# A change to a kernel

A Trainium2 kernel in raw Bass. Each change is traced through the code before it is run; then its result is given, and at the end why.

## The inputs

From the reference program:

~~~python
D_MODEL = 1024
BATCH = 1
SEQ = 512
DEPTH = 1
CHUNK = 64
D_RNN = 1024
RNN_BLOCKS = 16
RNN_BLOCK_DIM = D_RNN // RNN_BLOCKS
CONV_WIDTH = 4
LRU_C = 8.0
N_HEADS = 16
N_KV_HEADS = 4
HEAD_DIM = 64
D_ATTN = N_HEADS * HEAD_DIM
D_KV = N_KV_HEADS * HEAD_DIM
IDX_HEADS = 8
IDX_DIM = 64
TOPK_MAX = 256
D_FF = 4 * D_MODEL
N_BRANCHES = 2
EPS = 1e-6
SPLITS = (D_RNN, D_RNN, D_ATTN, D_KV, D_KV, IDX_HEADS * IDX_DIM, IDX_DIM, IDX_HEADS, N_BRANCHES * D_MODEL)
D_IN = D_RNN + D_RNN + D_ATTN + D_KV + D_KV + IDX_HEADS * IDX_DIM + IDX_DIM + IDX_HEADS + N_BRANCHES * D_MODEL
MEM_LEN = 256
GLA_HEADS = 4
GLA_DK = 64
GLA_DV = 128
GLA_RANK = 16
GLA_TAU = 16.0
GLA_CHUNK = 64
SWA_HEADS = 8
SWA_KV_HEADS = 2
SWA_DH = 64
WINDOW = 128
REL_BUCKETS = 32
REL_MAX_DIST = 128
CROSS_HEADS = 4
CROSS_DH = D_MODEL // CROSS_HEADS
D_FF_2 = 2816
CONV_WIDTH_2 = 3
GLA_KW = GLA_HEADS * GLA_DK
GLA_VW = GLA_HEADS * GLA_DV
SWA_QW = SWA_HEADS * SWA_DH
SWA_KVW = SWA_KV_HEADS * SWA_DH
def setup_inputs(seed=0):
    out = dict(first_inputs(seed))
    for name, value in second_inputs(seed + 1).items():
        if name != "x":
            out[name + "_2"] = value
    return out
def setup_inputs(seed=0):
    import zlib
    import numpy as np
    out = dict(_drawn_inputs(seed))
    spreads = {}
    factors = {'norm1_w': 3.591,
     'rg_ba': 8.0,
     'rg_bx': 8.0,
     'q_norm_w': 8.0,
     'k_norm_w': 8.0,
     'idx_k_norm_w': 6.307,
     'gate_b': 8.0,
     'norm2_w': 2.814,
     'norm_mix_2': 4.761,
     'b_alpha_2': 3.636,
     'gla_gain_2': 8.0,
     'sinks_2': 45.048,
     'norm_cross_2': 8.0,
     'norm_mem_2': 8.0,
     'norm_ffn_2': 15.76,
     'conv_b_2': 32.405,
     'norm_final_2': 8.076}
    for name, (base, spread) in spreads.items():
        noise = np.random.default_rng([zlib.crc32(name.encode()), seed]).standard_normal(out[name].shape)
        drawn = base * np.exp(spread * noise) if base else spread * noise
        out[name] = __import__('jax').numpy.asarray(drawn.astype(out[name].dtype))
    for name, factor in factors.items():
        out[name] = (out[name] * factor).astype(out[name].dtype)
    return out
~~~

## The kernel

This version passes the check below. Parts that the changes do not touch are left out, as marked.

~~~python
from contextlib import ExitStack
import numpy as np
import concourse.bass as bass
from concourse import mybir
F32 = mybir.dt.float32
F32R = mybir.dt.float32r
BF16 = mybir.dt.bfloat16
I32 = mybir.dt.int32
ALU = mybir.AluOpType
ACT = mybir.ActivationFunctionType
AX = mybir.AxisListType.X
ds = bass.ds
P = 128
T = 512
D = 1024
KT = D // P
# ... lines 17 to 19 left out
SLOTS = 4
# ... lines 21 to 25 left out
J_RNN = 17
# ... lines 27 to 41 left out
NVEC = 0
for _name, _n in (("norm1", 8), ("conv_w", 32), ("conv_b", 8), ("ba", 8), ("bx", 8), ("lam", 8), ("qn", 1),
                  ("kn", 1), ("ikn", 1), ("gate_b", 16), ("norm2", 8), ("mix", 8), ("b_alpha", 2), ("gla", 1),
                  ("sinks", 8), ("cross", 8), ("mem", 8), ("ffn", 8), ("conv_w2", 132), ("conv_b2", 44),
                  ("final", 8)):
    VEC[_name] = NVEC
    NVEC += _n
# ... lines 49 to 54 stand in the diff
GELU_B = 0.044715
class Steps:
    def __init__(self, eng, sem):
        self.eng, self.sem, self.n, self.more = eng, sem, 0, 0
    def did(self, ins):
        ins.then_inc(self.sem, 1)
        self.n += 1
    def wait(self):
        self.eng.wait_ge(self.sem, self.more + self.n)
    def enter(self, i, per):
        self.more = self.more + i * per
        return self.n
    def leave(self, began, count, per, more):
        assert self.n - began == per, (self.n - began, per)
        self.n, self.more = began + per * count, more
def heads_of_tile(t):
    return (t, 4 + t) if t < 4 else (4 + t, 8 + t)
def build(nc, w_all, x_t, mem_t, vecs, consts, sel_c, rg_w, consts2, row_table, out):
    with ExitStack() as ctx:
        def sb(name, shape, dt=F32):
            return ctx.enter_context(nc.sbuf_tensor(name, shape, dt))
        def sem(name):
            return ctx.enter_context(nc.semaphore(name))
# ... lines 78 to 80 left out
        a_hi = sb("a_hi", [P, KT, T], F32R)
        a_lo = sb("a_lo", [P, KT, T], F32R)
        b_hi = sb("b_hi", [P, KT, T], F32R)
        b_lo = sb("b_lo", [P, KT, T], F32R)
        vec = sb("vec", [P, NVEC])
        cst = sb("cst", [P, 4 * P + 4])
        ident = cst[:, 0:P]
        unseen = cst[:, P:P + 64]
        masked = cst[:, P + 64:2 * P]
        halves = cst[:, 2 * P:2 * P + 2]
        ones2 = cst[:, 2 * P + 2:2 * P + 4]
# ... lines 92 to 98 stand in the diff
        acc = sb("acc", [P, T])
        row = acc
        rstd = sb("rstd", [P, T])
        arena = sb("arena", [P, 38, T])
        x = arena[:, 30:38, :]
        def tiles(i, n=1):
            return arena[:, i:i + n, :]
# ... lines 106 to 109 left out
        kz = tiles(20, 4)
        vz = tiles(24, 4).rearrange("p g (t c) -> p g t c", c=P)
# ... lines 112 to 120 left out
        gate = arena[:, 19, :]
        sg1 = tiles(20, 8)
        act_t = tiles(0, 2)
        act_s = tiles(2, 2)
        PAD = 8
        rx = [flat(tiles(32, 2))[:, 0:PAD + T], flat(tiles(34, 2))[:, 0:PAD + T]]
        rg = [arena[:, 0, :], arena[:, 1, :]]
        rc = [arena[:, 2, :], arena[:, 3, :]]
# ... lines 129 to 135 stand in the diff
        w_alpha = c2[:, 0:256]
        rel_rows = c2[:, 256:384]
        bucket = c2[:, 384:768]
        g_qd = tiles(19, 4)
        g_ki = tiles(23, 2)
        g_ke = tiles(25, 2).rearrange("p a b -> p (a b)").rearrange("p (t c) -> p t c", c=256)
        g_bc = tiles(27, 2)
        g_e = arena[:, 29, :]
        g_vt = [arena[:, i, :].rearrange("p (t c) -> p t c", c=P) for i in (27, 28, 29, 0)]
# ... lines 145 to 168 left out
        job_ps = [ctx.enter_context(nc.psum_tensor(f"job{i}", [P, T], F32)) for i in range(2)]
        s_ps = [ctx.enter_context(nc.psum_tensor(f"score{i}", [P, T], F32)) for i in range(3)]
        t_ps = [ctx.enter_context(nc.psum_tensor(f"turn{i}", [P, T], F32)) for i in range(2)]
        o_ps = ctx.enter_context(nc.psum_tensor("o", [P, T], F32))
        sums = o_ps[:, 0:P].rearrange("p (t c) -> p t c", c=32)
        raw_landed = [sem(f"raw_landed{i}") for i in range(SLOTS)]
        x_landed = [sem(f"x_landed{i}") for i in range(4)]
        SEMS = {}
        def s(name):
            if name not in SEMS:
                SEMS[name] = sem(name)
            return SEMS[name]
        def vcol(name, i=0, n=1):
            if isinstance(i, int):
                return vec[:, VEC[name] + i:VEC[name] + i + n]
            return vec[:, ds(i + VEC[name], n)]
        def at(t, i):
            return t[:, i, :] if isinstance(i, int) else flat(t[:, ds(i, 1), :])
        block = ctx.enter_context(nc.Block())
        stop = build.stop
        splits = {17: 22, J_END: J_END}.get(stop, stop + 3)
# ... lines 190 to 195 stand in the diff
                    sp.wait_ge(s("lo_ready"), i * SLOTS + (sl + 1 - SLOTS))
                    sp.dma_start(raw[:, sl], w_all[ds(i * SLOTS + sl, 1)].rearrange("a p c -> p (a c)")).then_inc(
                        raw_landed[sl], 16)
# ... lines 199 to 206 stand in the diff
                    nc.gpsimd.tensor_tensor(w_lo[:, sl], raw[:, sl], w_hi[:, sl].bitcast(F32),
                                            ALU.subtract).then_inc(s("lo_ready"), 1)
            with pool.Fori(0, splits // SLOTS) as i:
                rest(i, SLOTS)
            rest(splits // SLOTS, splits % SLOTS)
# ... lines 212 to 225 left out
        def _(pe):
            mm, tp = nc.tensor.matmul, nc.tensor.transpose
            def block_of(k, kts, hi, lo, n=T, last=7):
                sl, ps = k % SLOTS, job_ps[k % 2]
# ... lines 230 to 235 left out
            def open_job(k, m=0):
                pe.wait_ge(s("lo_ready"), 4 * m + (k + 1))
                if not (isinstance(m, int) and k + 4 * m < 2):
                    pe.wait_ge(s("job_taken"), 4 * m + (k - 1))
            def job(k, hi, lo, m=0, n=T, last=7, tiles_ready=None):
                open_job(k, m)
                if tiles_ready is None:
                    block_of(k, range(last + 1), hi, lo, n, last).then_inc(s("job_done"), 1)
                    return
                counts, base = tiles_ready
                for kt in range(last + 1):
                    pe.wait_ge(counts, base + kt + 1)
                    ins = block_of(k, [kt], hi, lo, n, last)
                ins.then_inc(s("job_done"), 1)
            def sum_stat(src, col, rhs):
                for t in range(QT):
                    ins = mm(sums[:, t, col:col + 2], src[:, t * P:t * P + P], rhs, start=True, stop=True)
                return ins
            def turn_stat(c):
                pe.wait_ge(s("st_inv"), c + 1)
                for t in range(QT):
# ... lines 257 to 263 stand in the diff
            def norm_spread(c):
# ... lines 265 to 272 stand in the diff
            job(J_IQ + 1, a_hi, a_lo)
            pe.wait_ge(s("qk_sq"), 1)
            sum_stat(sq[:, 0], 0, halves).then_inc(s("st_sum"), 1)
            job(J_IQ + 2, a_hi, a_lo)
            turn_stat(1)
            for t in range(QT):
                ins = tp(t_ps[1][:, t * P:t * P + P], p1[:, 0, t * P:t * P + P], ident)
# ... lines 280 to 282 left out
            spread(0, t_ps[0][:]).then_inc(s("qk_spread"), 1)
# ... lines 284 to 287 left out
            pe.wait_ge(s("job_taken"), 5)
# ... lines 289 to 294 left out
            job(J_V, a_hi, a_lo)
            job(J_V + 1, a_hi, a_lo)
            pe.wait_ge(s("qk_sq"), 2)
            sum_stat(sq[:, 1], 0, halves).then_inc(s("qk_sum"), 1)
            with pe.Fori(0, 2) as i:
                for k in range(4):
                    job(J_Q + k, a_hi, a_lo, m=i)
                    pe.wait_ge(s("qk_sq"), 4 * i + (k + 3))
                    for t in range(QT):
# ... lines 304 to 311 stand in the diff
                for t in range(QT):
# ... lines 313 to 324 stand in the diff
                for c in range(2):
                    ins = mm(s_ps[c][:], rgw[:, u, c * P:c * P + P], rc[u], start=True, stop=True)
                ins.then_inc(s("rnn_mm"), 1)
            def rnn_body(i, ahead):
                job(J_RNN + 2, a_hi, a_lo, m=i)
                job(J_RNN + 3, a_hi, a_lo, m=i)
                rnn_gates(0, i)
                if ahead:
                    job(J_RNN + 4, a_hi, a_lo, m=i)
# ... lines 334 to 342 left out
            def head(kvt, i, hh):
                u, half = hh // 2, hh % 2
                n, m0 = kvt * 8 + hh, i * 4
                k, m = J_MIX + n, i
                hi, lo = (a_hi, a_lo) if half == 0 else (b_hi, b_lo)
                def scores(qt, ps):
                    w = P * (qt + 1)
                    mm(ps[:, 0:w], identb[:], keep[:, qt, 0:w], start=True, stop=False)
                    mm(ps[:, 0:w], q_now[:, u, qt * P:qt * P + P], kz[:, 2 * kvt + half, 0:w],
                       start=False, stop=True).then_inc(s("att_mm"), 1)
                if half == 0:
                    pe.wait_ge(s("q_copied"), i * 2 + (kvt * 4 + u + 1))
# ... lines 355 to 360 stand in the diff
                scores(2, s_ps[2])
                block_of(k, range(3, 6), hi, lo)
                pe.wait_ge(s("att_prob"), m0 * 4 + (4 * n + 1))
                for kt in range(4):
                    ins = tp(t_ps[0][:, kt * P:kt * P + P], prob[:, 3, kt * P:kt * P + P], ident)
                ins.then_inc(s("att_turn"), 1)
                pe.wait_ge(s("att_prob"), m0 * 4 + (4 * n + 3))
                tp(t_ps[1][:, 0:P], prob[:, 0, 0:P], ident)
                for kt in range(2):
                    ins = tp(t_ps[1][:, P + kt * P:2 * P + kt * P], prob[:, 1, kt * P:kt * P + P], ident)
# ... lines 371 to 377 left out
                block_of(k, range(7, 8), hi, lo).then_inc(s("job_done"), 1)
# ... lines 379 to 416 left out
            if stop > 137:
# ... lines 418 to 426 left out
                pe.wait_ge(s("job_taken"), J_IN2 + 13)
                mm(s_ps[2][:, 0:384], rel_rows, bucket, start=True, stop=True).then_inc(s("rel_mm"), 1)
# ... lines 429 to 460 left out
                for h in range(4):
                    ps = (o_ps, s_ps[1])[h % 2]
# ... lines 463 to 473 left out
                for h in range(4):
# ... lines 475 to 478 left out
                    ins.then_inc(s("st_sum") if h == 3 else s("go_sum"), 1)
# ... lines 480 to 546 left out
            if stop > 172:
# ... lines 548 to 551 left out
                ins.then_inc(s("st_sum"), 1)
# ... lines 553 to 559 left out
                pe.wait_ge(s("job_taken"), J_OC)
# ... lines 561 to 619 left out
        def _(act):
            fn = nc.scalar.activation
            def split(k, m=0):
                sl = k % SLOTS
                act.wait_ge(raw_landed[sl], 16 * m + 16 * (k // SLOTS + 1))
                if not (isinstance(m, int) and k + 4 * m < SLOTS):
                    act.wait_ge(s("job_done"), 4 * m + (k - 3))
                fn(w_hi[:, sl], raw[:, sl], ACT.Copy).then_inc(s("hi_ready"), 1)
            def root(c):
                act.wait_ge(s("st_ms"), c + 1)
                fn(stat_cols(c), stat_cols(c), ACT.Sqrt).then_inc(s("st_root"), 1)
            def rows(c):
                act.wait_ge(s("st_turn"), c + 1)
                fn(row[:], s_ps[2][:], ACT.Copy).then_inc(s("st_row"), 1)
            def take_rstd(n, dst=None, w=T):
                act.wait_ge(s("norm_spread"), n)
                fn(rstd[:] if dst is None else dst, t_ps[0][:, 0:w], ACT.Copy).then_inc(s("rstd_ready"), 1)
            def square_tile(n, f, src):
                if 8 * n + f >= 2:
                    act.wait_ge(s("acc_done"), max(8 * n + f - 1, 1))
                fn(sq[:, f % 2, :], src, ACT.Square).then_inc(s("sq_ready"), 1)
            def prep(n, f, name, hi):
                square_tile(n, f, x[:, f, :])
                fn(hi[:, f, :], x[:, f, :], ACT.Copy, scale=vcol(name, f)).then_inc(s("xhi_ready"), 1)
            def load_x():
# ... lines 645 to 655 stand in the diff
            act.wait_ge(s("lam_step"), 2)
# ... lines 657 to 666 stand in the diff
            take_rstd(1)
            split(5)
            act.wait_ge(s("job_taken"), 1)
            act.wait_ge(s("acc_done"), 8)
            fn(sq[:, 0, :], p1[:, 0, :], ACT.Square).then_inc(s("qk_sq"), 1)
            split(6)
            root(1)
            rows(1)
            act.wait_ge(s("iw_turned"), 1)
            fn(iw, t_ps[1][:].rearrange("p (t c) -> p t c", c=P)[:, :, 64:72], ACT.Copy,
               scale=float((64 ** -0.5) * (8 ** -0.5))).then_inc(s("iw_ready"), 1)
# ... lines 678 to 682 left out
            for n in range(24):
# ... lines 684 to 687 left out
                fn(rel[:, n % 2, 0:P * (t + 1)], s_ps[n % 3][:, 0:P * (t + 1)], ACT.Relu).then_inc(s("idx_relu"), 1)
                if n == 12:
                    act.wait_ge(s("job_taken"), J_K + 1)
                    fn(sq[:, 1, :], p1[:, J_K, :], ACT.Square).then_inc(s("qk_sq"), 1)
            split(10)
            act.wait_ge(s("job_taken"), J_K + 2)
            fn(sq[:, 0, :], p1[:, J_K + 1, :], ACT.Square).then_inc(s("qk_sq"), 1)
            split(11)
            with act.Fori(0, 2) as i:
                for c in range(4):
                    split(J_Q + 3 + c, i)
# ... lines 699 to 712 stand in the diff
                def conv_head(u, i):
                    act.wait_ge(s("job_taken"), i * 4 + (J_RNN + 2 * u + 1))
                    f = i * 2 + u
                    fn(rc[u], rx[u][:, PAD:PAD + T], ACT.Identity, scale=vcol("conv_w", f + 24),
                       bias=vcol("conv_b", f)).then_inc(s("conv_head"), 1)
                def gelu_square(u, i):
                    act.wait_ge(s("job_taken"), i * 4 + (J_RNN + 2 * u + 2))
                    fn(sq[:, u, :], rg[u], ACT.Square).then_inc(s("gelu_sq"), 1)
                def rnn_decay(u, i):
                    f, n = i * 2 + u, i * 2 + (u + 1)
                    act.wait_ge(s("rnn_mm"), n)
                    fn(rr[u], s_ps[0][:], ACT.Tanh, scale=0.5, bias=half_ba_at(f)).then_inc(s("act_step"), 1)
                    fn(ri[u], s_ps[1][:], ACT.Tanh, scale=0.5, bias=half_bx_at(f)).then_inc(s("rnn_tanh"), 1)
                    act.wait_ge(s("rnn_tanh"), n)
                    fn(ra[u], rr[u], ACT.Exp, scale=half_lam_at(f), bias=half_lam_at(f)).then_inc(s("act_step"), 1)
                    fn(rr[u], rr[u], ACT.Tanh, scale=neg_half_lam_at(f), bias=neg_half_lam_at(f)).then_inc(
# ... lines 729 to 739 left out
                def rnn_pair(i, ahead):
                    act.dma_start(rgw, rg_w[ds(i * 2, 2)].rearrange("f p c -> p f c")).then_inc(
                        s("rgw_landed"), 16)
                    conv_head(0, i)
                    gelu_square(0, i)
                    split(J_RNN + 5, i)
                    conv_head(1, i)
                    split(J_RNN + 6, i)
                    gelu_square(1, i)
                    rnn_decay(0, i)
                    if ahead:
                        split(J_RNN + 7, i)
                    rnn_decay(1, i)
                    for u in range(2):
                        act.wait_ge(s("gelu_p"), i * 2 + (u + 1))
                        fn(sq[:, u, :], sq[:, u, :], ACT.Tanh).then_inc(s("gelu_tanh"), 1)
                    if ahead:
                        split(J_RNN + 8, i)
                    for u in range(2):
                        act.wait_ge(s("rnn_m"), i * 2 + (u + 1))
                        fn(rt[u], rt[u], ACT.Sqrt, scale=0.25).then_inc(s("rnn_root"), 1)
                    for u in range(2):
                        act.wait_ge(s("rnn_y"), i * 2 + (u + 1))
                        fn(at(b_hi, i * 2 + u), rc[u], ACT.Copy).then_inc(s("rhi_ready"), 1)
                with act.Fori(0, 3) as i:
                    rnn_pair(i, True)
# ... lines 766 to 772 stand in the diff
                        for u in range(2):
                            fn(q_now[:, u, :], at(q_raw, i * 2 + (kvt * 4 + u)), ACT.Copy).then_inc(s("q_copied"), 1)
                        for hh in range(4):
                            n, half, f = kvt * 8 + hh, hh % 2, i * 2 + (kvt * 4 + hh // 2)
                            split(J_MIX + n + 3, i)
                            for e, qt in enumerate((3, 1, 0, 2)):
                                w = P * (qt + 1)
                                ps = (s_ps[2], s_ps[1], s_ps[2], s_ps[0])[qt]
                                act.wait_ge(s("att_max"), i * 16 + (4 * n + e + 1))
                                fn(prob[:, qt, 0:w], ps[:, 0:w], ACT.Exp, bias=nmax[:, qt:qt + 1],
                                   accum_out=rsum[:, qt:qt + 1]).then_inc(s("att_exp"), 1)
                            for e, qt in enumerate((3, 2)):
# ... lines 785 to 787 left out
                                fn(prob_t[:, 0:qt + 1, qt * P:qt * P + P],
                                   t_ps[0][:, 0:P * (qt + 1)].rearrange("p (k c) -> p k c", c=P),
                                   ACT.Copy).then_inc(s("turn_act"), 1)
                            if half == 0:
                                act.wait_ge(s("job_taken"), i * 4 + (J_MIX + n + 1))
                                act.wait_ge(s("params_ready"), 1)
                                fn(gate, gate, ACT.Tanh, scale=0.5, bias=scol(48, f)).then_inc(s("gate_ready"), 1)
                            else:
                                act.wait_ge(s("att_pv"), i * 4 + (n + 2))
                                fn(at(arena, f + Y_ATT), o_ps[:], ACT.Copy).then_inc(s("att_out"), 1)
            if stop > 49:
# ... lines 799 to 801 left out
                with act.Fori(0, 2) as i:
                    for c in range(4):
                        split(J_G1 + 3 + c, i)
                        fn(at(b_hi, i * 4 + c), at(y_att, i * 4 + c), ACT.Copy).then_inc(s("yhi_ready"), 1)
                        act.wait_ge(s("job_taken"), i * 4 + (J_G1 + c + 1))
                        fn(at(sg1, i * 4 + c), at(sg1, i * 4 + c), ACT.Tanh, scale=0.5,
                           bias=scol(56, i * 4 + c)).then_inc(s("sg_ready"), 1)
                with act.Fori(0, 2) as i:
                    for c in range(4):
                        split(J_OA + 3 + c, i)
                        act.wait_ge(s("mix_ready"), i * 4 + (c + 1))
                        fn(at(a_hi, i * 4 + c), at(mix, i * 4 + c), ACT.Copy, scale=0.5).then_inc(s("mhi_ready"), 1)
                for f in range(8):
                    split(J_OUT + 3 + f)
                    act.wait_ge(s("job_taken"), J_OUT + f + 1)
                    prep(1, f, "norm2", b_hi)
            if stop > 73:
                def ff_hidden(c, g, i):
                    n = g * 8 + i * 4 + (c + 1)
                    act.wait_ge(s("job_taken"), g * 16 + i * 4 + (J_FF + c + 1))
                    fn(act_s[:, c % 2, :], act_t[:, c % 2, :], ACT.Square).then_inc(s("ff_sq"), 1)
                    fn(at(a_hi, i * 4 + c), act_t[:, c % 2, :], ACT.Square).then_inc(s("fhi_ready"), 1)
# ... lines 824 to 848 left out
                for f in range(8):
                    split(J_FF + 59 + f)
                    act.wait_ge(s("job_taken"), J_FF + 57 + f)
                    prep(2, f, "mix", b_hi)
            if stop > 137:
# ... lines 854 to 863 left out
                fn(row_sb[:, 0:384], s_ps[2][:, 0:384], ACT.Copy).then_inc(s("rel_row"), 1)
                act.wait_ge(s("rel_row"), 1)
                act.dma_start(row_table, row_sb[0:8, 0:384]).then_inc(s("row_stored"), 16)
                for c in range(2):
                    act.wait_ge(s("z_min"), c + 1)
                    fn(sq[:, c, :], s_ps[c][:], ACT.Abs, bias=vcol("b_alpha", c)).then_inc(s("gla_ln"), 1)
                act.wait_ge(s("gla_ln"), 2)
                for c in range(2):
                    fn(sq[:, c, :], sq[:, c, :], ACT.Exp, scale=-1.0).then_inc(s("gla_ln"), 1)
                act.wait_ge(s("gla_ln"), 4)
                for c in range(2):
                    fn(sq[:, c, :], sq[:, c, :], ACT.Ln, bias=1.0).then_inc(s("gla_ln"), 1)
                act.wait_ge(s("row_stored"), 16)
                for c in range(2):
# ... lines 878 to 880 left out
                    else:
                        act.wait_ge(s("g_end_ready"), 1)
                        fn(g_dec, g_end, ACT.Exp, scale=1 / 16).then_inc(s("gla_dec"), 1)
                    fn(g_e, g_bc[:, c, :], ACT.Exp, scale=1 / 16).then_inc(s("gla_exp"), 1)
                    fn(sq[:, 0, :], g_bc[:, c, :], ACT.Exp, scale=-1 / 16).then_inc(s("gla_exp"), 1)
                    act.wait_ge(s("gla_left"), c + 1)
                    fn(sq[:, 1, :], sq[:, 1, :], ACT.Exp, scale=1 / 16).then_inc(s("gla_exp"), 1)
                act.wait_ge(s("gk_end"), 2)
                for h in range(4):
                    act.wait_ge(s("gv_turned"), h + 1)
                    fn(g_vt[h], t_ps[h % 2][:].rearrange("p (t c) -> p t c", c=P), ACT.Copy).then_inc(
# ... lines 892 to 910 left out
            if stop > 156:
# ... lines 912 to 959 left out
                for f in range(8):
# ... lines 961 to 965 left out
                    fn(a_hi[:, f, 0:MEM], memx[:, f, :], ACT.Copy, scale=vcol("mem", f)).then_inc(s("memhi"), 1)
            if stop > 172:
# ... lines 968 to 977 left out
                for c in range(4):
                    act.wait_ge(s("cv_turned"), c + 1)
                    fn(c_v[:, :, 2 * c * P:(2 * c + 2) * P], t_ps[c % 2][:].rearrange("p (e c) -> p e c", c=2 * P),
                       ACT.Copy).then_inc(s("cv_ready"), 1)
# ... lines 982 to 989 left out
                for c in range(4):
                    for e in range(2):
                        act.wait_ge(s("cr_turn"), 2 * c + e + 1)
                        fn(c_pt[c % 2][:, e, :], t_ps[e][:], ACT.Copy).then_inc(s("cr_pt"), 1)
                    if c < 3:
                        cross_exp(c + 1)
                    for k in range(2):
                        act.wait_ge(s("cr_pv"), 2 * c + k + 1)
                        fn(a_hi[:, 2 * c + k, :], job_ps[k][:], ACT.Copy).then_inc(s("chi_ready"), 1)
                for f in range(8):
                    split(J_OC + 3 + f)
                    act.wait_ge(s("job_taken"), J_OC + f + 1)
                    prep(4, f, "ffn", b_hi)
            if stop > 196:
                def ff2_pair(p, job0, i, f, m):
                    for u in range(2):
                        act.wait_ge(s("job_taken"), i * 4 + (job0 + u + 1))
                        col = i * 2 + (22 * u + p)
                        fn(f_c[u], f_u[u][:, PAD:PAD + T], ACT.Identity, scale=vcol("conv_w2", col + 88),
                           bias=vcol("conv_b2", col)).then_inc(s("f_head"), 1)
# ... lines 1010 to 1012 left out
                    fn(at(a_hi, i * 2 + f), f_h, ACT.Copy).then_inc(s("hhi_ready"), 1)
                k, done = J_FF2, 0
                for gi, g in enumerate(FF2_GROUPS):
# ... lines 1016 to 1035 left out
                    else:
                        for f in range(8):
                            if k + 3 + f < J_END:
                                split(k + 3 + f)
                            act.wait_ge(s("job_taken"), k + f + 1)
# ... lines 1041 to 1050 left out
        def _(dve):
            v = nc.vector
            st = Steps(dve, s("dve_step"))
            did, settle = st.did, st.wait
            def stt(out_, a, sc, b, op0=ALU.mult, op1=ALU.mult):
                return v.scalar_tensor_tensor(out=out_, in0=a, scalar=sc, in1=b, op0=op0, op1=op1)
            def tt(out_, a, b, op):
                return v.tensor_tensor(out_, a, b, op)
# ... lines 1059 to 1064 left out
            def take(k, dst, m=0, w=T, by=None):
                done(k, m)
                tt(dst, job_ps[k % 2][:, 0:w], rstd[:] if by is None else by, ALU.mult).then_inc(s("job_taken"), 1)
            def inverse(c, parts):
                dve.wait_ge(s("st_sum"), c + 1)
# ... lines 1070 to 1078 left out
            def add_square(n, f):
                dve.wait_ge(s("sq_ready"), 8 * n + f + 1)
                if f == 0:
                    v.tensor_copy(acc[:], sq[:, 0, :]).then_inc(s("acc_done"), 1)
                else:
                    dve.wait_ge(s("acc_done"), 8 * n + f)
# ... lines 1085 to 1094 stand in the diff
            settle()
            did(tt(small[:, 8:16], small[:, 8:16], small[:, 0:8], ALU.add))
            settle()
            did(ts(half_lam, small[:, 8:16], -4.0))
            did(ts(neg_half_lam, small[:, 8:16], 4.0))
# ... lines 1100 to 1108 stand in the diff
            take(J_IK, p1[:, 0, :])
            take(J_IQ, p1[:, 1, :])
            take(J_IQ + 1, p1[:, 2, :])
            inverse(1, [(rbuf[:, :, 0:2], sums[:, :, 0:2], 1.0 / 64, EPS)])
            take(J_IQ + 2, p1[:, 3, :])
            dve.wait_ge(s("qk_spread"), 1)
            dve.wait_ge(s("job_taken"), 1)
            settle()
            stt(ikz[0:64, 0, :], p1[0:64, 0, :], vcol("ikn")[0:64], t_ps[0][0:64, :]).then_inc(s("ik_normed"), 1)
# ... lines 1118 to 1136 left out
            for c in range(8):
# ... lines 1138 to 1145 left out
                take(J_Q + c, p1[:, J_Q + c, :])
            settle()
            did(v.memset(keep[:, 0, 0:64], 0.0))
            did(v.tensor_copy(keep[:, 0, 64:P], masked))
            for t in (1, 2, 3):
                w = P * (t + 1)
                ins = ts(keep[:, t, 0:w], score[:, t - 1, 0:w], (UNSEEN + TAKEN) / 2, MASKED, ALU.is_gt, ALU.mult)
                if t < 3:
                    did(ins)
# ... lines 1155 to 1164 stand in the diff
                        ps[64:128, :]).then_inc(s("qk_normed"), 1)
                else:
                    q = p1[:, J_Q + n - 2, :]
                    stt(q, q, vcol("qn"), ps[:]).then_inc(s("qk_normed"), 1)
            if stop > 17:
                def conv_tail(u, i):
                    for j in range(3):
                        dve.wait_ge(s("conv_head"), i * 2 + (u + 1)) if j == 0 else settle()
                        ins = stt(rc[u], rx[u][:, PAD - 3 + j:PAD - 3 + j + T], vcol("conv_w", i * 2 + (u + 8 * j)),
                                  rc[u], ALU.mult, ALU.add)
# ... lines 1175 to 1196 stand in the diff
                        did(tt(rt[u], ra[u], ra[u], ALU.mult))
                        settle()
                        stt(rt[u], rt[u], 1.0, rr[u], ALU.add, ALU.mult).then_inc(s("rnn_m"), 1)
                        dve.wait_ge(s("conv_done"), n)
# ... lines 1201 to 1206 stand in the diff
                        dve.wait_ge(s("rnn_root"), n)
                        did(tt(ri[u], ri[u], rt[u], ALU.mult))
                        settle()
                        did(v.tensor_tensor_scan(rr[u], ra[u], ri[u], 0.0, ALU.mult, ALU.add))
                        settle()
                        stt(rc[u], sq[:, u, :], 0.5, rr[u]).then_inc(s("rnn_y"), 1)
                    for u in range(2):
                        n = i * 2 + (u + 1)
                        dve.wait_ge(s("rhi_ready"), n)
# ... lines 1216 to 1222 stand in the diff
                    with dve.Fori(0, 2) as i:
                        began = st.enter(i, 20)
                        for hh in range(4):
                            n, half, f = kvt * 8 + hh, hh % 2, i * 2 + (kvt * 4 + hh // 2)
                            order = (3, 1, 0, 2)
                            def row_max(e):
                                qt = order[e]
                                w, ps = P * (qt + 1), (s_ps[2], s_ps[1], s_ps[2], s_ps[0])[qt]
                                dve.wait_ge(s("att_mm"), i * 16 + (4 * n + e + 1))
                                v.tensor_reduce(nmax[:, qt:qt + 1], ps[:, 0:w], AX, ALU.max,
# ... lines 1233 to 1255 left out
                            else:
                                done(J_MIX + n, i)
                                dve.wait_ge(s("gate_ready"), i * 2 + (kvt * 4 + hh // 2 + 1))
                                stt(at(mix, f), gate, 1.0, job_ps[(J_MIX + n) % 2][:], ALU.add,
                                    ALU.mult).then_inc(s("job_taken"), 1)
                        st.leave(began, 2, 20, 0)
            if stop > 49:
                with dve.Fori(0, 2) as i:
                    for c in range(4):
                        take(J_G1 + c, at(sg1, i * 4 + c), m=i)
                        dve.wait_ge(s("yhi_ready"), i * 4 + (c + 1))
                        tt(at(b_lo, i * 4 + c), at(y_att, i * 4 + c), at(b_hi, i * 4 + c).bitcast(F32),
                           ALU.subtract).then_inc(s("ylo_ready"), 1)
                with dve.Fori(0, 2) as i:
                    began = st.enter(i, 0)
                    for c in range(4):
# ... lines 1272 to 1275 left out
                        stt(at(sg1, f), at(sg1, f), 1.0, job_ps[(J_OA + c) % 2][:], ALU.add, ALU.mult).then_inc(
                            s("job_taken"), 1)
                        dve.wait_ge(s("job_taken"), i * 4 + (J_OA + c + 1))
                        tt(at(mix, f), at(mix, f), at(sg1, f), ALU.add).then_inc(s("mix_ready"), 1)
                        dve.wait_ge(s("mhi_ready"), n)
                        stt(at(a_lo, f), at(mix, f), 0.5, at(a_hi, f).bitcast(F32), ALU.mult,
                            ALU.subtract).then_inc(s("mlo_ready"), 1)
                    st.leave(began, 2, 0, 0)
            def add_to_x(k, f):
                done(k)
                tt(x[:, f, :], x[:, f, :], job_ps[k % 2][:], ALU.add).then_inc(s("job_taken"), 1)
                dve.wait_ge(s("job_taken"), k + 1)
            if stop > 49:
                for f in range(8):
                    dve.wait_ge(x_landed[f // 2], 32)
                    add_to_x(J_OUT + f, f)
                    prep(1, f, "norm2", b_hi, b_lo)
            if stop > 73:
                def ff_hidden(c, g, i):
# ... lines 1295 to 1299 left out
                    stt(act_t[:, c % 2, :], job_ps[k % 2][:], 0.0, rstd[:], ALU.max, ALU.mult).then_inc(
                        s("job_taken"), 1)
                    dve.wait_ge(s("fhi_ready"), n)
                    tt(at(a_lo, i * 4 + c), act_s[:, c % 2, :], at(a_hi, i * 4 + c).bitcast(F32),
                       ALU.subtract).then_inc(s("flo_ready"), 1)
                def ff_down(c, g, i):
                    done(J_FF + 8 + c, g * 4 + i)
                    xf = at(x, i * 4 + c)
                    tt(xf, xf, job_ps[(J_FF + c) % 2][:], ALU.add).then_inc(s("job_taken"), 1)
# ... lines 1309 to 1328 left out
            if stop > 137:
# ... lines 1330 to 1339 left out
                for c in range(2):
                    ts(g_bc[:, c, :], s_ps[c][:], vcol("b_alpha", c), 0.0, ALU.add, ALU.min).then_inc(
# ... lines 1342 to 1470 left out
            if stop > 172:
# ... lines 1472 to 1485 left out
                for c in range(4):
# ... lines 1487 to 1493 left out
                    for k in range(2):
                        dve.wait_ge(s("chi_ready"), 2 * c + k + 1)
                        tt(a_lo[:, 2 * c + k, :], job_ps[k][:], a_hi[:, 2 * c + k, :].bitcast(F32),
                           ALU.subtract).then_inc(s("clo_ready"), 1)
# ... lines 1498 to 1500 left out
            if stop > 196:
# ... lines 1502 to 1505 left out
                def ff2_pair(p, job0, i, f, m):
                    for u in range(2):
                        take(job0 + u, f_u[u][:, PAD:PAD + T], m=i)
                        dve.wait_ge(s("job_taken"), i * 4 + (job0 + u + 1))
                        for j in range(2):
                            dve.wait_ge(s("f_head"), i * 4 + (2 * m + u + 1)) if j == 0 else settle()
# ... lines 1512 to 1518 left out
                    tt(f_h, f_s, f_c[1], ALU.mult).then_inc(s("f_prod"), 1)
                    dve.wait_ge(s("hhi_ready"), i * 2 + (m + 1))
                    dve.wait_ge(s("f_prod"), i * 2 + (m + 1))
                    tt(at(a_lo, i * 2 + f), f_h, at(a_hi, i * 2 + f).bitcast(F32), ALU.subtract).then_inc(
                        s("hlo_ready"), 1)
                k, before = J_FF2, 0
                for gi, g in enumerate(FF2_GROUPS):
# ... lines 1526 to 1529 left out
                    with dve.Fori(first, g // 2) as i:
                        began = st.enter(i - first if first else i, 4)
# ... lines 1532 to 1535 left out
                    if gi < len(FF2_GROUPS) - 1:
                        with dve.Fori(0, 2) as i:
                            for c in range(4):
                                done(k + c, i)
                                xf = at(x, i * 4 + c)
                                tt(xf, xf, job_ps[(k + c) % 2][:], ALU.add).then_inc(s("job_taken"), 1)
# ... lines 1542 to 1548 left out
                for f in range(8):
                    stt(o_out[:, f, :], x[:, f, :], vcol("final", f), rstd[:]).then_inc(s("out_ready"), 1)
# ... lines 1551 to 1559 left out
    return np.stack([a, b], axis=1).reshape((-1,) + a.shape[1:])
def layout(i):
# ... lines 1562 to 1564 left out
    rx, rg, q, k, v, iq, ik, iw, g = np.split(w, cuts, axis=1)
# ... lines 1566 to 1576 left out
    gq, gk, gv, gr, ga, sq, sk, sv = np.split(w2, np.cumsum((256, 256, 512, 512, 16, 512, 128)), axis=1)
    swa = [t + 4 * half for t in range(4) for half in range(2)]
    sq = sq.reshape(D, 8, 64)[:, swa].reshape(D, 512)
# ... lines 1580 to 1595 left out
    vecs = [columns(i["norm1_w"][0]), columns(i["conv_w"][0].reshape(-1)), columns(i["conv_b"][0]),
# ... lines 1597 to 1602 left out
    vecs = np.concatenate(vecs, axis=1)
    assert vecs.shape == (P, NVEC)
    wa, wx = i["rg_wa"][0], i["rg_wx"][0]
    rg_w = np.zeros((8, P, 2 * P), f32)
    for n in range(16):
        r = slice(64 * (n % 2), 64 * (n % 2) + 64)
        rg_w[n // 2, r, r] = wa[n]
        rg_w[n // 2, r, P + 64 * (n % 2):P + 64 * (n % 2) + 64] = wx[n]
    p, c = np.arange(P)[:, None], np.arange(P)[None, :]
# ... lines 1612 to 1618 stand in the diff
    dist = 255 - np.arange(384)
    d = np.maximum(dist, 0)
    large = 16 + (np.log(np.maximum(d, 1).astype(f32) / f32(16)) / f32(np.log(8.0)) * f32(16)).astype(np.int32)
    buckets = np.where(d < 16, d, np.minimum(large, 31))
    inside = (dist >= 0) & (dist < 128)
    bucket = np.zeros((P, 384), f32)
    bucket[buckets[inside], np.arange(384)[inside]] = 1
    bucket[32, ~inside] = MASKED
    rel = np.zeros((P, P), f32)
# ... lines 1628 to 1648 left out
~~~

## The check

Each version is built for the chip and then run in the instruction-level simulator with its race detector on. The run must end, and the outputs must be finite and agree with the reference within bounds. A version can fail by a data race, a semaphore race, a deadlock, NaN or inf, wrong values, a read of memory that it has not written, or a refusal by the build. The simulator fills memory that was never written with NaN and refuses most reads of bytes that still belong to an earlier tile. The race detector takes semaphore waits and drains, with what follows from them, as order. Queue order serves between TensorE's matmuls and transposes, except in the row-tile case below; on another engine it does not order a compute instruction's write after an earlier compute instruction's read, whatever the distance. It also counts as data races, when nothing orders them, two engines on one PSUM bank and 32-partition quadrant, reads included; two matmuls from different row tiles of one tiling mode into one bank and quadrant; and two Pool instructions in which different Q7 cores both read or both write the same 16 partitions, the cores being counted from each operand's start partition. A wait on an engine's compute instruction covers its earlier compute instructions. Most reads of SBUF or PSUM bytes last written under another tensor's name are refused, padding included.

## Change 1, to the kernel above

~~~diff
--- before.py
+++ after.py
@@ -49,6 +49,7 @@
 UNSEEN = -2.0e38
 TAKEN = -3.0e38
 TOP_K = 128
+SEL_ROWS = 32
 Y_ATT = 9
 MASKED = -1.0e30
 GELU_A = 0.7978845608028654
@@ -92,7 +93,7 @@
         flip = cst[:, 2 * P + 4:3 * P + 4]
         in_chunk = cst[:, 3 * P + 4:4 * P + 4]
         identb = sb("identb", [P, P], BF16)
-        sel = sb("sel", [P, 10, P])
+        sel = sb("sel", [SEL_ROWS, 10, P])
         rbuf = sb("rbuf", [P, QT, P])
         small = sb("small", [P, 144])
         sq = sb("sq", [P, 2, T])
@@ -129,7 +130,7 @@
         rr = [arena[:, 4, :], arena[:, 5, :]]
         ri = [arena[:, 6, :], arena[:, 7, :]]
         ra = [arena[:, 36, :], arena[:, 37, :]]
-        rt = [arena[:, 8, :], arena[:, 17, :]]
+        rt = [arena[:, 8, :], arena[:, 19, :]]
         rgw = tiles(30, 2)[:, :, 0:2 * P]
         in2 = tiles(0, 19)
         c2 = flat(tiles(27, 2))
@@ -190,6 +191,8 @@
         @block.sync
         def _(sp):
             for sl in range(SLOTS):
+                if sl >= 1:
+                    sp.wait_ge(x_landed[sl], 16)
                 sp.dma_start(raw[:, sl], w_all[sl]).then_inc(raw_landed[sl], 16)
             with sp.Fori(1, (splits + 3) // SLOTS) as i:
                 for sl in range(SLOTS):
@@ -199,8 +202,6 @@
         @block.gpsimd
         def _(pool):
             nc.gpsimd.memset(rbuf[:], 0.0).then_inc(s("zeroed"), 1)
-            nc.gpsimd.memset(kz, 0.0).then_inc(s("zeroed"), 1)
-            nc.gpsimd.memset(vz, 0.0).then_inc(s("zeroed"), 1)
             def rest(i, slots):
                 for sl in range(slots):
                     pool.wait_ge(s("hi_ready"), i * SLOTS + (sl + 1))
@@ -257,7 +258,7 @@
                     ins = tp(s_ps[2][:, t * P:t * P + P], rbuf[:, t, :], ident)
                 ins.then_inc(s("st_turn"), 1)
             def spread(t, ps):
-                return mm(ps, sel[:, t, :], row[:], start=True, stop=True)
+                return mm(ps, sel[:, t, :], row[0:SEL_ROWS, :], start=True, stop=True)
             def norm_stat(c, n):
                 pe.wait_ge(s("acc_done"), 8 * n + 8)
                 sum_stat(acc, 0, ones2).then_inc(s("st_sum"), 1)
@@ -265,8 +266,8 @@
                 turn_stat(c)
                 pe.wait_ge(s("st_row"), c + 1)
                 spread(0, t_ps[0][:]).then_inc(s("norm_spread"), 1)
-            pe.wait_ge(s("const_landed"), 48)
             job(J_IK, a_hi, a_lo, tiles_ready=(s("xlo_ready"), 0))
+            pe.wait_ge(s("const_landed"), 32)
             norm_stat(0, 0)
             job(J_IQ, a_hi, a_lo)
             norm_spread(0)
@@ -304,8 +305,6 @@
                         ins = mm(o_ps[:, ds(i * 8 + (t * 32 + 2 * k + 2), 2)], sq[:, k % 2, t * P:t * P + P],
                                  halves, start=True, stop=True)
                     ins.then_inc(s("qk_sum"), 1)
-            pe.wait_ge(s("qk_sq"), 11)
-            sum_stat(sq[:, 0], 18, halves).then_inc(s("st_sum"), 1)
             turn_v = [t_ps[0], t_ps[1]]
             pe.wait_ge(s("iw_ready"), 1)
             for c in range(2):
@@ -313,12 +312,16 @@
                     ins = tp(turn_v[c][:, t * P:t * P + P], p1[:, J_V + c, t * P:t * P + P], ident)
                 ins.then_inc(s("v_turned"), 1)
             job(J_RNN, a_hi, a_lo)
+            pe.wait_ge(s("qk_sq"), 11)
+            sum_stat(sq[:, 0], 18, halves).then_inc(s("st_sum"), 1)
             job(J_RNN + 1, a_hi, a_lo)
             turn_stat(2)
             pe.wait_ge(s("st_row"), 3)
+            pe.wait_ge(s("vz_ready"), 2)
             for n in range(10):
-                pe.wait_ge(s("vz_ready"), 2) if n < 2 else pe.wait_ge(s("qk_normed"), n)
-                spread(n, t_ps[n % 2][:]).then_inc(s("qk_spread"), 1)
+                if n >= 4:
+                    pe.wait_ge(s("qk_normed"), n - 3)
+                spread(n, (t_ps + s_ps)[n % 4][:]).then_inc(s("qk_spread"), 1)
             def rnn_gates(u, i):
                 pe.wait_ge(s("conv_done"), i * 2 + (u + 1))
                 pe.wait_ge(s("rgw_landed"), (i + 1) * 16)
@@ -355,6 +358,8 @@
                 scores(3, s_ps[0])
                 scores(1, s_ps[1])
                 scores(0, s_ps[2])
+                if hh == 1:
+                    pe.wait_ge(s("rlo_ready"), 8)
                 open_job(k, m)
                 block_of(k, range(0, 3), hi, lo)
                 pe.wait_ge(s("att_exp"), m0 * 4 + (4 * n + 3))
@@ -645,11 +650,11 @@
                 for c in range(4):
                     act.dma_start(x[:, 2 * c:2 * c + 2, :],
                                   x_t[2 * c:2 * c + 2].rearrange("k p t -> p k t")).then_inc(x_landed[c], 16)
+            act.dma_start(vec[:], vecs).then_inc(s("vec_landed"), 16)
             load_x()
-            act.dma_start(vec[:], vecs).then_inc(s("const_landed"), 16)
             act.dma_start(cst[:], consts).then_inc(s("const_landed"), 16)
             act.dma_start(sel[:], sel_c).then_inc(s("const_landed"), 16)
-            act.wait_ge(s("const_landed"), 48)
+            act.wait_ge(s("vec_landed"), 16)
             fn(small[:, 0:8], vcol("lam", 0, 8), ACT.Abs).then_inc(s("lam_step"), 1)
             act.wait_ge(s("lam_step"), 1)
             fn(small[:, 0:8], small[:, 0:8], ACT.Exp, scale=-1.0).then_inc(s("lam_step"), 1)
@@ -657,10 +662,13 @@
             fn(small[:, 0:8], small[:, 0:8], ACT.Ln, bias=1.0).then_inc(s("lam_step"), 1)
             for f in range(8):
                 act.wait_ge(x_landed[f // 2], 16)
-                prep(0, f, "norm1", a_hi)
-                if f in (2, 4, 6):
-                    split(f // 2 - 1)
-            split(3)
+                fn(a_hi[:, f, :], x[:, f, :], ACT.Copy, scale=vcol("norm1", f)).then_inc(s("xhi_ready"), 1)
+                if f == 0:
+                    split(0)
+            for f in range(8):
+                if f in (0, 3, 6):
+                    split(1 + f // 3)
+                square_tile(0, f, x[:, f, :])
             root(0)
             split(4)
             rows(0)
@@ -699,14 +707,14 @@
                     act.wait_ge(s("job_taken"), i * 4 + (J_Q + c + 1))
                     act.wait_ge(s("qk_sum"), i * 4 + (c + 1))
                     fn(sq[:, (c + 1) % 2, :], at(p1, i * 4 + (J_Q + c)), ACT.Square).then_inc(s("qk_sq"), 1)
-            root(2)
-            act.wait_ge(s("zeroed"), 3)
+            act.wait_ge(s("kv_zeroed"), 2)
             for c in range(2):
                 act.wait_ge(s("v_turned"), c + 1)
                 v4 = t_ps[c][:].rearrange("p (t c) -> p t c", c=P)
                 fn(vz[:, 2 * c, :, 0:64], v4[:, :, 0:64], ACT.Copy)
                 fn(vz[:, 2 * c + 1, :, 64:128], v4[:, :, 64:128], ACT.Copy).then_inc(s("vz_ready"), 1)
             split(J_RNN + 3)
+            root(2)
             split(J_RNN + 4)
             rows(2)
             if stop > 17:
@@ -766,7 +774,6 @@
                 rnn_pair(3, False)
             if stop > 33:
                 act.wait_ge(s("qk_normed"), 10)
-                act.wait_ge(s("rlo_ready"), 8)
                 act.sem_inc(s("att_out"), 1)
                 for kvt in range(2):
                     with act.Fori(0, 2) as i:
@@ -1085,10 +1092,18 @@
                     tt(acc[:], acc[:], sq[:, f % 2, :], ALU.add).then_inc(s("acc_done"), 1)
             def prep(n, f, name, hi, lo):
                 add_square(n, f)
+                lo_part(n, f, name, hi, lo)
+            def lo_part(n, f, name, hi, lo):
                 dve.wait_ge(s("xhi_ready"), 8 * n + f + 1)
                 stt(lo[:, f, :], x[:, f, :], vcol(name, f), hi[:, f, :].bitcast(F32), ALU.mult,
                     ALU.subtract).then_inc(s("xlo_ready"), 1)
-            dve.wait_ge(s("const_landed"), 48)
+            dve.wait_ge(s("vec_landed"), 16)
+            for f in range(8):
+                dve.wait_ge(x_landed[f // 2], 16)
+                lo_part(0, f, "norm1", a_hi, a_lo)
+            for f in range(8):
+                add_square(0, f)
+            dve.wait_ge(s("const_landed"), 32)
             v.tensor_copy(identb[:], ident).then_inc(s("identb_ready"), 1)
             did(ts(small[:, 8:16], vcol("lam", 0, 8), -1.0, 0.0, ALU.mult, ALU.max))
             dve.wait_ge(s("lam_step"), 3)
@@ -1100,9 +1115,8 @@
             did(ts(half_ba, vcol("ba", 0, 8), 0.5))
             did(ts(half_bx, vcol("bx", 0, 8), 0.5))
             ts(half_gb, vcol("gate_b", 0, 16), 0.5).then_inc(s("params_ready"), 1)
-            for f in range(8):
-                dve.wait_ge(x_landed[f // 2], 16)
-                prep(0, f, "norm1", a_hi, a_lo)
+            v.memset(kz, 0.0).then_inc(s("kv_zeroed"), 1)
+            v.memset(vz, 0.0).then_inc(s("kv_zeroed"), 1)
             did(v.memset(ikz, 0.0))
             norm_inverse(0)
             dve.wait_ge(s("rstd_ready"), 1)
@@ -1155,10 +1169,10 @@
             ins.then_inc(s("keep_ready"), 1)
             inverse(2, [(rbuf[:, :, 0:4], sums[:, :, 0:4], 1.0 / 64, EPS),
                         (rbuf[:, :, 4:20], sums[:, :, 4:20], 1.0, 64 * EPS)])
-            dve.wait_ge(s("zeroed"), 3)
+            dve.wait_ge(s("kv_zeroed"), 2)
             for n in range(10):
                 dve.wait_ge(s("qk_spread"), n + 2)
-                ps = t_ps[n % 2]
+                ps = (t_ps + s_ps)[n % 4]
                 if n < 2:
                     did(stt(kz[0:64, 2 * n, :], p1[0:64, J_K + n, :], vcol("kn")[0:64], ps[0:64, :]))
                     stt(kz[64:128, 2 * n + 1, :], p1[64:128, J_K + n, :], vcol("kn")[64:128],
@@ -1175,22 +1189,21 @@
                         if j < 2:
                             did(ins)
                     ins.then_inc(s("conv_done"), 1)
-                for u in range(2):
-                    did(v.memset(rx[u][:, 0:PAD], 0.0))
-                settle()
-                with dve.Fori(0, 4) as i:
-                    began = st.enter(i, 16)
-                    for u in range(2):
-                        take(J_RNN + 2 * u, rx[u][:, PAD:PAD + T], m=i)
-                        take(J_RNN + 2 * u + 1, rg[u], m=i)
-                        dve.wait_ge(s("job_taken"), i * 4 + (J_RNN + 2 * u + 2))
-                        conv_tail(u, i)
+                def rnn_pair(i, ahead):
+                    dve.wait_ge(s("job_taken"), i * 4 + (J_RNN + 1))
+                    conv_tail(0, i)
+                    take(J_RNN + 2, rx[1][:, PAD:PAD + T], m=i)
+                    take(J_RNN + 3, rg[1], m=i)
+                    dve.wait_ge(s("job_taken"), i * 4 + (J_RNN + 4))
+                    conv_tail(1, i)
                     for u in range(2):
                         n = i * 2 + (u + 1)
                         dve.wait_ge(s("gelu_sq"), n)
                         did(ts(sq[:, u, :], sq[:, u, :], GELU_A * GELU_B, GELU_A, ALU.mult, ALU.add))
                         settle()
                         tt(sq[:, u, :], sq[:, u, :], rg[u], ALU.mult).then_inc(s("gelu_p"), 1)
+                    if ahead:
+                        take(J_RNN + 4, rx[0][:, PAD:PAD + T], m=i)
                     for u in range(2):
                         n = i * 2 + (u + 1)
                         dve.wait_ge(s("rnn_a"), n)
@@ -1201,6 +1214,8 @@
                         did(stt(ri[u], ri[u], 1.0, rc[u], ALU.add, ALU.mult))
                         dve.wait_ge(s("gelu_tanh"), n)
                         did(stt(sq[:, u, :], sq[:, u, :], 1.0, rg[u], ALU.add, ALU.mult))
+                    if ahead:
+                        take(J_RNN + 5, rg[0], m=i)
                     settle()
                     for u in range(2):
                         n = i * 2 + (u + 1)
@@ -1216,7 +1231,16 @@
                         dve.wait_ge(s("rnn_y"), n)
                         tt(at(b_lo, i * 2 + u), rc[u], at(b_hi, i * 2 + u).bitcast(F32), ALU.subtract).then_inc(
                             s("rlo_ready"), 1)
-                    st.leave(began, 4, 16, 0)
+                for u in range(2):
+                    did(v.memset(rx[u][:, 0:PAD], 0.0))
+                settle()
+                take(J_RNN, rx[0][:, PAD:PAD + T])
+                take(J_RNN + 1, rg[0])
+                with dve.Fori(0, 3) as i:
+                    began = st.enter(i, 16)
+                    rnn_pair(i, True)
+                    st.leave(began, 3, 16, 0)
+                rnn_pair(3, False)
             if stop > 33:
                 dve.wait_ge(s("qk_normed"), 10)
                 for kvt in range(2):
@@ -1612,7 +1636,7 @@
     first = (p < 64) + 0 * np.arange(64)
     consts = np.concatenate([(p == c), first * UNSEEN, first * MASKED, p < 64, p >= 64, np.ones((P, 2)),
                              p + c == P - 1, (p <= c) & (p // 64 == c // 64)], axis=1).astype(f32)
-    sel = np.zeros((P, 10, P), f32)
+    sel = np.zeros((SEL_ROWS, 10, P), f32)
     for t in range(10):
         sel[2 * t, t, 0:64] = 1
         sel[2 * t + 1, t, 64:128] = 1
~~~

### Trace

1. Hunks in order.
 - `SEL_ROWS = 32`; `sel` shrinks to [32, 10, P]; the numpy `sel` shrinks with it.
 - `rt[1]` moves from arena 17 to arena 19.
 - SP waits `x_landed[sl]` before the weight loads of slots 1 to 3.
 - Pool drops the `kz` and `vz` memsets; DVE makes them, under `kv_zeroed`.
 - `spread` reads `row[0:SEL_ROWS]`.
 - PE's `const_landed` wait becomes 32 and moves after `job(J_IK)`.
 - The third statistic's `sum_stat` moves after `job(J_RNN)`; the ten spreads rotate over four banks.
 - PE waits `rlo_ready` 8 at `hh == 1`; ACT loses that wait.
 - ACT and DVE split norm1 into high parts, low parts and squares; `vec_landed` is new; `root(2)` moves.
 - DVE's RNN loop becomes `rnn_pair(i, ahead)`, which takes the next pair's first two jobs early.

2. `sel`. Row 2t+1 with t = 9 is 19, below 32. `rbuf` columns 20 to 31 are zeroed by Pool's memset, so the turned rows 20 to 31 are finite. Stationary and moving operands both have 32 partitions starting at 0. Legal.

3. Start-up loads. ACT issues `vec`, then x, then the two constants, and SP waits on x, which depends on nothing of SP. The two constant DMAs give 32, which PE and DVE wait for. `vec` has its own semaphore, waited at 16 by ACT and DVE before the first `vcol`. Whether an omitted line still waits for 48 cannot be seen. No cycle shows.

4. norm1. ACT writes all eight `a_hi` tiles, with `split(0)` after the first. DVE's eight `lo_part` calls need only `xhi_ready` f+1. The squares then alternate `sq` slots: f = 2 waits `acc_done` 1, f = 7 waits 6, which is the add of tile 5 in the same slot. `split(1)`, `split(2)`, `split(3)` fall at f = 0, 3, 6 and need no `job_done`. PE's job 0 needs `lo_ready` 1 and the eight `xlo_ready`. Closed.

5. Does DVE write `rbuf` before Pool's memset ends? `inverse(0)` waits `st_sum`, which PE raises after waiting `lo_ready` 1, an increment Pool makes after the memset. Ordered. `kz` and `vz` are set by DVE; ACT and DVE both wait `kv_zeroed` 2 before filling them.

6. Third statistic. PE turns V, runs job 17, waits `qk_sq` 11 (1 + 2 + 8 squares), sums, and runs job 18. Job 18 needs `lo_ready` 19, and ACT's loop has split up to 19. It needs `job_taken` 17, the last Q take. ACT then copies V, `split(20)` waits `job_done` 17, and `root(2)` waits `st_ms` 3. `split(21)` waits `job_done` 18, met by job 17. No deadlock.

7. Spread banks. `(t_ps + s_ps)[n % 4]` gives turn0, turn1, score0, score1. Spread 4 reuses turn0 and waits `qk_normed` 1; spread 9 waits 6. Spreads 6 and 7 leave score0 and score1 being read by DVE, and `rnn_gates(0)` writes those banks. It first waits `conv_done` 1, a later DVE instruction, which covers those reads. ACT's earlier Relu reads are covered by `qk_sq` 11. Closed.

8. RNN counts on DVE. Per pair: conv_tail 2 + 2, gelu 2, `rt` 2, `ri` 2, `sq` 2, then 2 + 2, which is 16, as `st.enter(i, 16)` says. Takes: 2 before the loop, 4 in each of three trips, 2 in the last pair: 16. Job 21 (`J_RNN + 4`) needs `job_taken` 20, which take 19 gives, so the early take blocks nobody.

9. Do the early takes overwrite something DVE still reads? `take(J_RNN + 4, rx[0])` follows `conv_tail(1)`, whose `settle()` covers `conv_tail(0)`'s reads, and ACT's `conv_head(0)` was waited for. `take(J_RNN + 5, rg[0])` follows the u = 0 `stt` that reads `rg[0]`; the u = 1 pass has `did(tt(rt[u], ...))` and `settle()` in between, so that read is complete. Both closed.

10. What did the old position of the take order for ACT? `conv_head(0, i)` does `act.wait_ge(s("job_taken"), i * 4 + (J_RNN + 2 * u + 1))` and writes `rc[0]`, arena 2. For i = 1 the value is 22.
 Before the change, the 22nd take was the first line of DVE trip 1, after trip 0's `tt(at(b_lo, i * 2 + u), rc[u], ...)`. The wait therefore covered DVE's last reads of `rc`.
 Now the 22nd take is `take(J_RNN + 4, rx[0]..., m=0)`, placed after `gelu_p` in trip 0. The `b_lo` subtraction comes several instructions later.

11. Does another ACT wait close this? At the end of trip 0 ACT waits `rnn_y` 1 and 2 and copies `rc[0]`, `rc[1]` into `b_hi`, raising `rhi_ready`. `rnn_y` is raised by the `stt` that writes `rc`, before the subtraction. The subtraction itself waits `rhi_ready`, so it starts only after ACT's copy.
 Trip 1 of `rnn_pair` then issues the `rgw` DMA and `conv_head(0, 1)`, whose sole wait (22) was met long ago. DVE's read of `rc[0]` for `b_lo` tile 0 and ACT's write of `rc[0]` are unordered. Its completion signal is `rlo_ready`, and no printed ACT line of the RNN waits for it. `rnn_pair` and `conv_head` are printed whole, so no omitted line stands in that path.
 The Trainium skill's overview says the engines run in parallel and synchronize only through semaphores, so ACT's position in its queue gives no order against DVE.

12. Does timing hide it? ACT has only one more tile copy (u = 1) before `conv_head(0, 1)`, while DVE starts the u = 0 subtraction only behind its u = 1 `stt`. The read may finish first, but the check takes order from waits, not from times. The same gap recurs on entering trips 2 and 3, with waits 26 and 30.

13. Remaining places. `sq[:, 0]` in the next `gelu_square` is safe, as ACT waited `rnn_y`. `rt[1]` in arena 19 is last read by DVE's `ri` product, followed by `settle()`, before `gate` uses that tile. The removed ACT wait on `rlo_ready` is replaced on PE at the first odd head, before `b_hi` and `b_lo` are used; the place of `q_now` is left out.

14. Weighing. Early steps build and run without a visible stall, and the values would be right if DVE's read wins. The first fault met is the write-after-read on `rc[0]` at the passage from RNN trip 0 to trip 1: ACT's `conv_head(0, 1)` against DVE's low-part subtraction. It is unordered on every schedule, and the forecast is a data race.

Verdict before the run: it fails with a data race (chance of passing: 5 in 100).

### Result

The version failed with a data race.

~~~text
RaceCondition: Single-core race (core 0)
WRITE(arena) without proper synchronization with prior op READ(arena) which is DVE instruction #225, but this WRITE is only synchronized with DVE instructions through #224.
Prior Instruction I-8053 : DVE TensorTensor out=[dt.float32r@b_lo_set:R[DVE_tmp_8060][[4096, 128], [1, 512]]] in=[dt.float32@arena_set+1024:[[19456, 128], [1, 512]], dt.float32@b_hi_set:R[DVE_tmp_8058][[4096, 128], [1, 512]]] op=AluOpType.subtract  update:S[rlo_ready]++1
Current Instruction I-5265 : ACT Activation out=[dt.float32@arena_set+1024:[[19456, 128], [1, 512]]] in=[dt.float32@arena_set+16392:[[19456, 128], [1, 512]], dt.float32@vec_set:R[Activation_tmp_5257][[326, 128], [1, 1]], dt.float32@vec_set:R[Activation_tmp_5263][[326, 128], [1, 1]], 0] func=ActivationFunctionType.Identity  update:S[conv_head]++1
~~~

## Trying a fix

Steps 10 and 11 found it. `arena` +1024 is tile 2, `rc[0]`; DVE #225 (I-8053) is the `b_lo` subtraction raising `rlo_ready`, I-5265 is ACT's `conv_head(0, i)`, covered only through #224. ACT must wait for the previous pair's two `rlo_ready` increments before rewriting `rc`.

~~~diff
--- before.py
+++ after.py
@@ -749,4 +749,5 @@
                     act.dma_start(rgw, rg_w[ds(i * 2, 2)].rearrange("f p c -> p f c")).then_inc(
                         s("rgw_landed"), 16)
+                    act.wait_ge(s("rlo_ready"), i * 2)
                     conv_head(0, i)
                     gelu_square(0, i)
~~~

The wait asks for 0, 2, 4 and 6, so both `rc` tiles are free before either `conv_head`, in the loop and in the last pair. The DVE subtractions need only `rhi_ready`, raised by ACT earlier, so no cycle arises, and the early takes stay. The risk is a fault further on: attention starts without ACT's wait for 8, and the place of `q_now` is left out. The move of `rt[1]` likely freed it, which favours a pass. Chance of passing: 85 in 100.

The patched version passed the check.

The pass confirms that these waits order the `rc` reads; the patched version was not run on a chip. The patch cures the fault and keeps the early takes. `conv_head(0, i)` needs only `i * 2 - 1` for i above 0, so its overlap with the u = 1 subtraction is given up. "need only `rhi_ready`" is false: the subtractions also wait for DVE's own `rnn_y`. What the forecast calls likely of `q_now` guesses at left-out lines.

## Why change 1 failed

The check's own rule decides the case: a wait on an engine's compute instruction covers its earlier compute instructions, and nothing later. Before the change the take that `conv_head` waited for stood behind both subtractions of the previous pair, so `job_taken` protected `rc` without naming it. The Trainium skill's overview calls unsynced concurrent access a real hazard, so a chip run could corrupt `b_lo`; ACT's second copy may hide it (not run).

The trace in hindsight. The forecast was right, and steps 10 and 11 decided it. Steps 8 and 10 hold on a recount: 16 `did` per pair, 16 takes, and a wait of 22 met by the early take; so does step 6's `qk_sq` 1 + 2 + 8 = 11. Step 3 left open an omitted wait for 48, and step 13 the place of `q_now`; the patched version keeps those parts, and its pass shows that neither makes the check fail. Step 12's recurrence on later trips is not separately shown by the message. The trace named no second fault.

To carry over. When a take or other signalling instruction is moved earlier to run ahead, list every wait on its semaphore and check which of the engine's reads and writes, now behind that instruction, the wait used to cover, here the read of `rc[0]` under `job_taken`.
